# Second half of the down projection (`down12`): weight sums formed by accumulating DMAs, with scratch slots re-divided and remaining sums moved to VectorE

A Trainium2 kernel in Tile, reviewed for correctness before it was run.

## The reference

~~~python
import jax, jax.numpy as jnp
from jax import lax
import numpy as np
D_MODEL = 1024
BATCH = 1
SEQ = 1024
DEPTH = 1
DEC_BATCH = 8
DEC_SEQ = 16
PAST_LEN = 512
CHUNK = 64
MIX_WIDTH = D_MODEL
DN_WIDTH = MIX_WIDTH // 2
DN_HEADS = 4
DN_HEAD_DIM = DN_WIDTH // DN_HEADS
CONV_WIDTH = 4
CONV_CH = 3 * DN_WIDTH
POOL_WIDTH = MIX_WIDTH - DN_WIDTH
POOL_WINDOWS = (2, 4, 8, 16)
POOL_GROUPS = len(POOL_WINDOWS)
POOL_GROUP_DIM = POOL_WIDTH // POOL_GROUPS
POOL_HIST = max(POOL_WINDOWS) - 1
D_FF = 2816
N_IN = 4 * DN_WIDTH + 2 * DN_HEADS + POOL_WIDTH
EPS = 1e-6
kernel_name = "hybrid_deltanet_pool_macaron_step"
def rms_norm(x, w):
    x32 = x.astype(jnp.float32)
    y = x32 * lax.rsqrt(jnp.mean(x32 * x32, axis=-1, keepdims=True) + EPS)
    return (y * w.astype(jnp.float32)).astype(x.dtype)
def l2_norm(x):
    x32 = x.astype(jnp.float32)
    return x32 * lax.rsqrt(jnp.sum(x32 * x32, axis=-1, keepdims=True) + EPS)
def swiglu(x, w_gate, w_up, w_down):
    return (jax.nn.silu(x @ w_gate) * (x @ w_up)) @ w_down
def causal_dwconv(x, buf, w):
    L = x.shape[1]
    xpad = jnp.concatenate([buf.astype(x.dtype), x], axis=1)
    y = xpad[:, 0:L] * w[0]
    for j in range(1, CONV_WIDTH):
        y = y + xpad[:, j:j + L] * w[j]
    return y, xpad[:, -(CONV_WIDTH - 1):]
def gated_delta_rule(q, k, v, g, beta, s0, chunk):
    B, L, H, dk = q.shape
    dv = v.shape[-1]
    n = L // chunk
    f32 = jnp.float32
    def blocks(t):
        t = t.astype(f32).reshape((B, n, chunk) + t.shape[2:])
        return jnp.moveaxis(t, 2, 3)
    q, k, v, g, beta = blocks(q), blocks(k), blocks(v), blocks(g), blocks(beta)
    gc = jnp.cumsum(g, axis=-1)
    idx = jnp.arange(chunk)
    incl = idx[:, None] >= idx[None, :]
    strict = idx[:, None] > idx[None, :]
    decay = jnp.exp(jnp.where(incl, gc[..., :, None] - gc[..., None, :], -jnp.inf))
    kk = jnp.einsum('bnhid,bnhjd->bnhij', k, k)
    a_mat = jnp.where(strict, beta[..., :, None] * kk * decay, 0.0) + jnp.eye(chunk, dtype=f32)
    rhs = jnp.concatenate([v * beta[..., None], k * (beta * jnp.exp(gc))[..., None]], axis=-1)
    sol = lax.linalg.triangular_solve(a_mat, rhs, left_side=True, lower=True, unit_diagonal=True)
    u, w = sol[..., :dv], sol[..., dv:]
    qk = jnp.einsum('bnhid,bnhjd->bnhij', q, k) * decay
    g_last = gc[..., -1]
    q_dec = q * jnp.exp(gc)[..., None]
    k_dec = k * jnp.exp(g_last[..., None] - gc)[..., None]
    def step(S, xs):
        q_c, qk_c, u_c, w_c, k_c, gl = xs
        v_new = u_c - jnp.einsum('bhcd,bhde->bhce', w_c, S)
        o_c = jnp.einsum('bhcd,bhde->bhce', q_c, S) + jnp.einsum('bhij,bhje->bhie', qk_c, v_new)
        S = S * jnp.exp(gl)[..., None, None] + jnp.einsum('bhcd,bhce->bhde', k_c, v_new)
        return S, o_c
    xs = (jnp.moveaxis(q_dec, 1, 0), jnp.moveaxis(qk, 1, 0), jnp.moveaxis(u, 1, 0),
          jnp.moveaxis(w, 1, 0), jnp.moveaxis(k_dec, 1, 0), jnp.moveaxis(g_last, 1, 0))
    S, o = lax.scan(step, s0.astype(f32), xs)
    o = jnp.transpose(o, (1, 0, 3, 2, 4)).reshape(B, L, H, dv)
    return o, S
def multi_scale_pool(u, buf, w_pool, scale, pos0):
    B, L, _ = u.shape
    upad = jnp.concatenate([buf.astype(u.dtype), u], axis=1)
    cs = jnp.cumsum(upad.astype(jnp.float32), axis=1)
    cs = jnp.concatenate([jnp.zeros((B, 1, POOL_WIDTH), jnp.float32), cs], axis=1)
    pos = pos0 + jnp.arange(L)
    means = []
    for gi, win in enumerate(POOL_WINDOWS):
        sl = slice(gi * POOL_GROUP_DIM, (gi + 1) * POOL_GROUP_DIM)
        s = cs[:, POOL_HIST + 1:POOL_HIST + 1 + L, sl] - cs[:, POOL_HIST + 1 - win:POOL_HIST + 1 - win + L, sl]
        cnt = jnp.minimum(win, pos + 1).astype(jnp.float32)
        means.append(s / cnt[None, :, None])
    d = (jnp.concatenate(means, axis=-1) - u.astype(jnp.float32)).reshape(B, L, POOL_GROUPS, POOL_GROUP_DIM)
    z = jnp.einsum('blgc,gcd->blgd', d, w_pool.astype(jnp.float32)).reshape(B, L, POOL_WIDTH)
    z = z * scale.astype(jnp.float32)
    return z.astype(u.dtype), upad[:, -POOL_HIST:]
def mixer(h, w_in, conv_w, a_log, dt_bias, o_norm, w_pool, pool_scale, w_out,
          s0, conv_buf, pool_buf, pos0, chunk):
    B, L, _ = h.shape
    p = h @ w_in
    c1, c2, c3 = 3 * DN_WIDTH, 4 * DN_WIDTH, 4 * DN_WIDTH + DN_HEADS
    c4 = c3 + DN_HEADS
    qkv, gate, a, b, u = p[..., :c1], p[..., c1:c2], p[..., c2:c3], p[..., c3:c4], p[..., c4:]
    qkv, conv_new = causal_dwconv(qkv, conv_buf, conv_w)
    qkv = jax.nn.silu(qkv)
    q = qkv[..., :DN_WIDTH].reshape(B, L, DN_HEADS, DN_HEAD_DIM)
    k = qkv[..., DN_WIDTH:2 * DN_WIDTH].reshape(B, L, DN_HEADS, DN_HEAD_DIM)
    v = qkv[..., 2 * DN_WIDTH:].reshape(B, L, DN_HEADS, DN_HEAD_DIM)
    q = l2_norm(q) * (DN_HEAD_DIM ** -0.5)
    k = l2_norm(k)
    beta = jax.nn.sigmoid(b.astype(jnp.float32))
    g = -jnp.exp(a_log.astype(jnp.float32)) * jax.nn.softplus(a.astype(jnp.float32) + dt_bias.astype(jnp.float32))
    o, s_new = gated_delta_rule(q, k, v, g, beta, s0, chunk)
    o = rms_norm(o.astype(h.dtype), o_norm) * jax.nn.silu(gate.reshape(B, L, DN_HEADS, DN_HEAD_DIM))
    o = o.reshape(B, L, DN_WIDTH)
    z, pool_new = multi_scale_pool(u, pool_buf, w_pool, pool_scale, pos0)
    out = jnp.concatenate([o, z.astype(o.dtype)], axis=-1) @ w_out
    return out, s_new.astype(s0.dtype), conv_new, pool_new
def setup_inputs(seed: int = 0) -> dict:
    key = jax.random.key(seed)
    ks = jax.random.split(key, 24)
    f32 = jnp.float32
    nrm = lambda k, shape, s: jax.random.normal(k, shape, f32) * s
    dt = jnp.exp(jax.random.uniform(ks[10], (DEPTH, DN_HEADS), f32, np.log(1e-3), np.log(1e-1)))
    return {
        "x_prompt": nrm(ks[0], (BATCH, SEQ, D_MODEL), 1.0),
        "x_sample": nrm(ks[1], (DEC_BATCH, DEC_SEQ, D_MODEL), 1.0),
        "state_delta": nrm(ks[2], (DEPTH, DEC_BATCH, DN_HEADS, DN_HEAD_DIM, DN_HEAD_DIM), 0.05),
        "state_conv": nrm(ks[3], (DEPTH, DEC_BATCH, CONV_WIDTH - 1, CONV_CH), 1.0),
        "state_pool": nrm(ks[4], (DEPTH, DEC_BATCH, POOL_HIST, POOL_WIDTH), 1.0),
        "norm_ffn1": 1.0 + nrm(ks[5], (DEPTH, D_MODEL), 0.02),
        "w_ffn1_gate": nrm(ks[6], (DEPTH, D_MODEL, D_FF), D_MODEL ** -0.5),
        "w_ffn1_up": nrm(ks[7], (DEPTH, D_MODEL, D_FF), D_MODEL ** -0.5),
        "w_ffn1_down": nrm(ks[8], (DEPTH, D_FF, D_MODEL), D_FF ** -0.5),
        "norm_mix": 1.0 + nrm(ks[9], (DEPTH, D_MODEL), 0.02),
        "w_in": nrm(ks[11], (DEPTH, D_MODEL, N_IN), D_MODEL ** -0.5),
        "conv_w": nrm(ks[12], (DEPTH, CONV_WIDTH, CONV_CH), CONV_WIDTH ** -0.5),
        "a_log": jnp.log(jax.random.uniform(ks[13], (DEPTH, DN_HEADS), f32, 1.0, 16.0)),
        "dt_bias": dt + jnp.log(-jnp.expm1(-dt)),
        "o_norm": 1.0 + nrm(ks[14], (DEPTH, DN_HEAD_DIM), 0.02),
        "w_pool": nrm(ks[15], (DEPTH, POOL_GROUPS, POOL_GROUP_DIM, POOL_GROUP_DIM), POOL_GROUP_DIM ** -0.5),
        "pool_scale": 1.0 + nrm(ks[16], (DEPTH, POOL_WIDTH), 0.02),
        "w_out": nrm(ks[17], (DEPTH, MIX_WIDTH, D_MODEL), MIX_WIDTH ** -0.5),
        "norm_ffn2": 1.0 + nrm(ks[18], (DEPTH, D_MODEL), 0.02),
        "w_ffn2_gate": nrm(ks[19], (DEPTH, D_MODEL, D_FF), D_MODEL ** -0.5),
        "w_ffn2_up": nrm(ks[20], (DEPTH, D_MODEL, D_FF), D_MODEL ** -0.5),
        "w_ffn2_down": nrm(ks[21], (DEPTH, D_FF, D_MODEL), D_FF ** -0.5),
        "norm_final": 1.0 + nrm(ks[22], (D_MODEL,), 0.02),
    }
def reference(x_prompt, x_sample, state_delta, state_conv, state_pool,
              norm_ffn1, w_ffn1_gate, w_ffn1_up, w_ffn1_down, norm_mix, w_in, conv_w,
              a_log, dt_bias, o_norm, w_pool, pool_scale, w_out,
              norm_ffn2, w_ffn2_gate, w_ffn2_up, w_ffn2_down, norm_final):
    dt = x_prompt.dtype
    def layer(x, l, s0, conv_buf, pool_buf, pos0, chunk):
        x = x + 0.5 * swiglu(rms_norm(x, norm_ffn1[l]), w_ffn1_gate[l], w_ffn1_up[l], w_ffn1_down[l])
        m, s_new, conv_new, pool_new = mixer(rms_norm(x, norm_mix[l]), w_in[l], conv_w[l], a_log[l],
                                             dt_bias[l], o_norm[l], w_pool[l], pool_scale[l], w_out[l],
                                             s0, conv_buf, pool_buf, pos0, chunk)
        x = x + m
        x = x + 0.5 * swiglu(rms_norm(x, norm_ffn2[l]), w_ffn2_gate[l], w_ffn2_up[l], w_ffn2_down[l])
        return x, s_new, conv_new, pool_new
    xp = x_prompt
    p_delta, p_conv, p_pool = [], [], []
    for l in range(DEPTH):
        xp, s_new, c_new, q_new = layer(
            xp, l,
            jnp.zeros((BATCH, DN_HEADS, DN_HEAD_DIM, DN_HEAD_DIM), dt),
            jnp.zeros((BATCH, CONV_WIDTH - 1, CONV_CH), dt),
            jnp.zeros((BATCH, POOL_HIST, POOL_WIDTH), dt),
            0, CHUNK)
        p_delta.append(s_new); p_conv.append(c_new); p_pool.append(q_new)
    y_prompt = rms_norm(xp, norm_final)
    xs = x_sample
    s_delta, s_conv, s_pool = [], [], []
    for l in range(DEPTH):
        xs, s_new, c_new, q_new = layer(xs, l, state_delta[l], state_conv[l], state_pool[l],
                                        PAST_LEN, xs.shape[1])
        s_delta.append(s_new); s_conv.append(c_new); s_pool.append(q_new)
    y_sample = rms_norm(xs, norm_final)
    return (y_prompt, y_sample,
            jnp.stack(p_delta), jnp.stack(p_conv), jnp.stack(p_pool),
            jnp.stack(s_delta), jnp.stack(s_conv), jnp.stack(s_pool))
_drawn_inputs = setup_inputs
def setup_inputs(seed=0):
    import zlib
    import numpy as np
    out = dict(_drawn_inputs(seed))
    spreads = {}
    factors = {'norm_ffn1': 4.562,
     'o_norm': 8.0,
     'pool_scale': 5.667,
     'norm_ffn2': 8.0,
     'norm_final': 2.812}
    for name, (base, spread) in spreads.items():
        noise = np.random.default_rng([zlib.crc32(name.encode()), seed]).standard_normal(out[name].shape)
        drawn = base * np.exp(spread * noise) if base else spread * noise
        out[name] = __import__('jax').numpy.asarray(drawn.astype(out[name].dtype))
    for name, factor in factors.items():
        out[name] = (out[name] * factor).astype(out[name].dtype)
    return out
~~~

## The kernel before

This version passed the check below.

Parts that the change does not touch are left out, as marked.

~~~python
from contextlib import ExitStack
import concourse.bass as bass
import concourse.tile as tile
from concourse import mybir
from concourse._compat import with_exitstack
F32 = mybir.dt.float32
F32R = mybir.dt.float32r
AF = mybir.ActivationFunctionType
ALU = mybir.AluOpType
AX = mybir.AxisListType
P = 128
PRIO = 0
D = 1024
KT = D // P
DFF = 2816
NF = DFF // P
SEQ = 1024
NB, NS = 8, 16
TOK = SEQ + NB * NS
NH = 4
EPS = 1e-6
CHUNKS = [(0, 512), (512, 320), (832, 320)]
GROUPS = [(0, 4), (4, 3), (7, 4)]
ORDER = [2 * i + j for p, n in GROUPS for j in range(2) for i in range(p, p + n)]
HIST = 15
WINS = (2, 4, 8, 16)
C_ID, C_TRI, C_STRIL, C_TRIS, C_STRILS, C_BLK, C_M16, C_M32, C_M64, C_NBLK, C_LOW, C_LOWS = [i * P for i in range(12)]
C_E16 = 12 * P
C_IND = C_E16 + 16
C_REC = C_IND + 8
C_END = C_REC + 64
@with_exitstack
def trunk(ctx: ExitStack, tc: tile.TileContext, xin, s0, convst, poolst, cm_in, vec_in, small_in,
# ... lines 34 to 36 left out
    V, A, G, T, SY = nc.vector, nc.scalar, nc.gpsimd, nc.tensor, nc.sync
# ... lines 38 to 49 left out
    T = Products()
    const = ctx.enter_context(tc.tile_pool(name="const", bufs=1, side="left"))
    psum = ctx.enter_context(tc.tile_pool(name="psum", bufs=2, space=bass.MemoryType.PSUM))
    main = ctx.enter_context(tc.tile_pool(name="main", bufs=1, side="left"))
# ... lines 54 to 57 left out
    def pt(tag, shape=None):
        t = psum.tile([P, 512], F32, tag=tag, name=nm("ps_" + tag))
        return t
    vec = const.tile([P, 32 + 48 + 8 + 1], F32, tag="vec", name="vec")
    A.dma_start(vec, vec_in)
    ident = const.tile([P, P], F32, tag="ident", name="ident")
    ones = const.tile([P, P], F32, tag="ones", name="ones")
    V.memset(ones, 1.0)
    epst = const.tile([P, 1], F32, tag="epst", name="epst")
# ... lines 67 to 69 left out
    SIZE = {f"A{i}": 2048 for i in range(7)} | {f"B{i}": 2560 for i in range(7)} | {f"R{i}": 1024 for i in range(4)}
    SIZE |= {"Q": 2048} | {f"O{i}": 1024 for i in range(7)}
    SIZE |= {f"x{c}{i}": KT // 2 * n for c, (_, n) in enumerate(CHUNKS) for i in range(2)}
    def region(tag, dt=F32):
        return main.tile([P, SIZE[tag]], dt, tag=tag, name=nm(tag))
    for tag in SIZE:
        region(tag)
    X = [None] * 3
# ... lines 78 to 84 left out
    def xk(c, k):
        return X[c][k // 4][:, k % 4, :]
    class Slots:
        def __init__(self):
            self.mem, self.n = {}, {}
        def place(self, t, *items):
            o = 0
            for tag, cols, bufs in items:
# ... lines 93 to 96 left out
        def get(self, tag, *dims, slot=None):
            ring = self.mem[tag]
            if slot is None:
                slot = self.n.get(tag, 0)
                self.n[tag] = slot + 1
            size = 1
            for d in dims:
                size *= d
            t = ring[slot % len(ring)][:, :size]
            if len(dims) == 2:
                t = t.rearrange("p (a b) -> p a b", a=dims[0])
# ... lines 108 to 110 left out
    W = {}
    pending = []
    def pace(ins, most=1):
        with tc.issue_after(ins):
            for _ in range(min(most, len(pending))):
                pending.pop(0)()
    def weights(raws, splits):
        W.update(raws=raws, splits=splits, i=0)
    def load_unit(src, rows=None, e=None):
        return split_unit(fetch_unit(src, rows), e)
    def fetch_unit(src, rows=None, most=1):
        i = W["i"]
        W["i"] += 1
        m = len(rows) * P if rows else src.shape[-1]
        raw = region(W["raws"][i % len(W["raws"])])[:, :m]
        if rows:
            o = 0
# ... lines 128 to 150 left out
        T.matmul(out, wlo, mhi, start=False, stop=stop)
    def rstd_parts(c, tmp, r, fast=True, step=KT):
        o, n = CHUNKS[c]
        acc = None
        for k in range(KT):
            s = tmp("nacc" if k == 0 else "nsq")[:, :n]
            A.activation(s, xk(c, k), AF.Square)
            if acc is None:
                acc = s
            else:
                V.tensor_add(acc, acc, s)
            if (k + 1) % step == 0:
                yield
        if fast:
            yield from rstd_rest(n, acc, r)
        else:
            ss = pt("d")[:, :n]
            T.matmul(ss, ones, acc, start=True, stop=True)
            A.activation(r, ss, AF.Sqrt, bias=epst, scale=1.0 / D)
            V.reciprocal(r, r)
    def rstd_rest(n, accs, r):
        if not isinstance(accs, list):
            accs = [accs]
        at = [min(i, n - P) for i in range(0, n, P)]
        ss = pt("d")[:, :len(at)]
        for i, a in enumerate(at):
            for j, acc in enumerate(accs):
                T.matmul(ss[:, i:i + 1], acc[:, a:a + P], ones[:, 0:1], start=j == 0, stop=j == len(accs) - 1)
        rt = const.tile([P, 4], F32, tag="rt", name=nm("rt"), bufs=3)[:, :len(at)]
        V.tensor_scalar(rt, ss, 1.0 / D, EPS, ALU.mult, ALU.add)
        G.tensor_tensor(rt, rt, mhalf[:, :len(at)], ALU.pow)
        yield
        pr = pt("d")[:, :n]
        for i, a in enumerate(at):
            T.matmul(pr[:, a:a + P], rt[:, i:i + 1].to_broadcast([P, P]), ident, start=True, stop=True)
        A.copy(r, pr)
        return pr
    def rstd_of(c, tmp, r, fast):
        for _ in rstd_parts(c, tmp, r, fast):
            pass
        return r
    def scale_split(c, wi, hi, lo, tiles=range(KT)):
        for k in tiles:
            w = vec[:, wi * 8 + k:wi * 8 + k + 1]
            A.mul(hi[k], xk(c, k), w)
            V.scalar_tensor_tensor(lo[k], xk(c, k), w, hi[k].bitcast(F32), ALU.mult, ALU.subtract)
    def h_tiles(c):
        n = CHUNKS[c][1]
        t = [region(f"A{i}", F32R).rearrange("p (k n) -> p k n", n=n) for i in range(4)]
        return [[t[2 * j + k // 4][:, k % 4, :] for k in range(KT)] for j in range(2)]
    STEPS = "B11 B21 T2 T1 T3 T4 B22".split()
    DOWN = "T1 B11 B21 T2 B22 T3 T4".split()
    N = CHUNKS[1][1]
    N0 = CHUNKS[0][1]
    class Blocks:
        def __init__(self, ring):
            self.gs, self.ring, self.n = Slots(), ring, 0
        def piece(self, *src, more=None):
            m = src[0].shape[-1]
            t = region(self.ring[self.n % len(self.ring)], F32R)
            self.n += 1
            hi, lo = t[:, :m], t[:, 512:512 + m]
            if len(src) == 2:
                t = self.gs.get("s", m)
                G.tensor_add(t, *src)
                src = [t]
            src = src[0]
            if more:
                G.tensor_add(more[0], src, more[1])
            Blocks.high = A.copy(hi, src).ins
            Blocks.mark = V.tensor_sub(lo, src, hi.bitcast(F32)).ins
            return [x.rearrange("p (k c) -> p k c", c=P) for x in (hi, lo)]
        def product(self, ps, w, hs, start=True, stop=True):
            (whi, wlo), (hhi, hlo) = w, hs
            for k in range(len(hhi)):
                T.matmul(ps, whi[:, k, :], hhi[k], start=start and k == 0, stop=False, skip_group_check=True)
                T.matmul(ps, whi[:, k, :], hlo[k], start=False, stop=False, skip_group_check=True)
                T.matmul(ps, wlo[:, k, :], hhi[k], start=False, stop=stop and k == len(hhi) - 1, skip_group_check=True)
    def combine(l1, l2, r1, r2, put):
        put("B11", l1)
        V.tensor_sub(l1, l1, r1)
        yield
        put("T1", l1)
        yield
        put("B21", l2)
        V.tensor_sub(r1, r2, r1)
        yield
        put("B22", r2)
        yield
        V.scalar_tensor_tensor(r2, l1, -1.0, r2, ALU.mult, ALU.subtract)
        put("T2", r2)
        yield
        put("T3", r1)
        yield
        V.scalar_tensor_tensor(l2, r2, -1.0, l2, ALU.mult, ALU.subtract)
        put("T4", l2)
        yield
    def operands(wi, op):
        ns = Slots()
        ns.place(region("B6"), ("nacc", 512, 1), ("nsq", 512, 2), ("r", 512, 1))
        def split(name, src):
            t = region(f"B{STEPS.index(name)}", F32R)[:, :8 * N].rearrange("p (s k n) -> p s k n", s=2, k=4)
            A.copy(t[:, 0], src)
            V.tensor_sub(t[:, 1], src, t[:, 0].bitcast(F32))
            op[name] = [[t[:, s, k, :] for k in range(4)] for s in range(2)]
        (l1, l2), (r1, r2) = X[1], X[2]
        for c in (1, 2):
            r = ns.get("r", N)
            for _ in rstd_parts(c, lambda tag: ns.get(tag, 512), r):
                yield
            for k in range(KT):
                V.scalar_tensor_tensor(xk(c, k), xk(c, k), vec[:, wi * 8 + k:wi * 8 + k + 1], r, ALU.mult, ALU.mult)
                if k % 4 == 3:
                    yield
        yield from combine(l1, l2, r1, r2, split)
    def gate_up(wi, wg, wu, gk, H, RB, cs, ahead, norm, x0=None):
        bl = Blocks([f"O{i}" for i in range(7)])
        gs, piece, product = bl.gs, bl.piece, bl.product
        def load(f, most=1):
            raws = gs.get("raw", 1024), gs.get("raw", 1024)
            SY.dma_start(raws[0], wg[f])
            pace(SY.dma_start(raws[1], wu[f]).ins, most)
            return [r[:, i * 512:(i + 1) * 512] for r in raws for i in range(2)]
        rows, sums = {}, []
        def gated(f, c, t):
# ... lines 276 to 282 left out
            def put(name, src):
                j = DOWN.index(name)
                go = gs.get("go", 2, N)
                A.copy(go[:, 0], src)
                (V if name[0] == "B" else G).tensor_sub(go[:, 1], src, go[:, 0].bitcast(F32))
# ... lines 288 to 307 left out
        def temps():
            gs.place(region("x10"), ("p1", N, 4))
            gs.place(region("x11"), ("c2", N, 4))
            gs.place(region("x20", F32R), ("go", 2 * N, 2))
            gs.place(region("x21"), ("c3", N, 2), ("sum", 512, 1))
        def fifth(w):
            be, sm, c3 = pt("c")[:, :N], gs.get("sum", 512), gs.get("c3", N)
            product(be, piece(w[2], w[3], more=(sm, w[0])), op["T1"])
            A.mul(c3, be, -1.0)
            return c3, sm
        def left_gate(al, g1, g2):
            p1, ga = gs.get("p1", N), pt("b")[:, :N]
            w1 = piece(g1)
            product(al, w1, op["B11"])
            A.copy(p1, al)
            w2 = piece(g2)
            product(ga, w2, op["B21"])
            V.tensor_add(p1, p1, ga)
            A.activation(p1, p1, AF.Silu)
            return p1, w1, w2
        def right_gate(al, sm, g2, c3):
            c2, de = gs.get("c2", N), pt("d")[:, :N]
            product(al, piece(sm), op["T2"], False)
            V.tensor_sub(c2, al, c3)
            product(de, piece(sm, g2), op["B22"])
            V.tensor_add(c2, c2, de)
            A.activation(c2, c2, AF.Silu)
            return c2
        def right_up(f, al, g1, u1, c2, c3):
            product(al, piece(g1, u1), op["T3"], False)
            V.tensor_sub(c3, c3, al)
            V.tensor_mul(c2, c2, c3)
            gated(f, 2, c2)
        def left_up(f, al, w4, p1):
            product(al, w4, op["T4"], False)
            V.scalar_tensor_tensor(p1, al, -1.0, p1, ALU.mult, ALU.mult)
            gated(f, 1, p1)
        gs.place(region("Q"), ("raw", 1024, 1), ("s", 512, 2))
        for i in range(4):
            gs.place(region(f"R{i}"), ("raw", 1024, 1))
        op = {}
        build = operands(wi, op)
        def opening():
            raws = [gs.get("raw", 1024) for _ in range(4)]
            w = [[r[:, i * 512:(i + 1) * 512] for r in raws[2 * f:2 * f + 2] for i in range(2)] for f in range(2)]
            for i, (src, j) in enumerate(((wg, 0), (wu, 0), (wg, 1), (wu, 1))):
                for t in x0[1:3] if i == 1 else x0[i + (i > 0):][:1]:
                    t()
                SY.dma_start(w[0][j + 2 * (src is wu)], src[0][:, j * 512:(j + 1) * 512])
            SY.dma_start(ident, cm_in[:, :P])
            for src, raw in zip((wg, wu), raws[2:]):
                ins = SY.dma_start(raw, src[1]).ins
            pace(ins, len(pending))
# ... lines 361 to 363 left out
            for i, src in enumerate((g1, u1, g2, u2)):
                scale_split(0, wi, *H, range(2 * i, 2 * i + 1))
                if i % 2 == 0:
                    ws.append(piece(src))
                scale_split(0, wi, *H, range(2 * i + 1, 2 * i + 2))
                if i % 2 == 1:
                    ws.append(piece(src))
                    product(ps[0][0], ws[i - 1], H0[i // 2], i == 1, i == 3)
                    product(ps[0][1], ws[i], H0[i // 2], i == 1, i == 3)
            done = [gated0(f, *ps[f]) for f in range(2)]
            first = Blocks.high
            for i, src in enumerate(w[1]):
                w_ = piece(src)
                if i < 3:
                    with tc.issue_after(first):
                        next(norm, None)
                product(ps[1][i // 2], w_, H0[i % 2], i % 2 == 0, i % 2 == 1)
                if i == 2:
                    for _ in norm:
# ... lines 383 to 392 left out
        for f in range(2 if x0 else 0, ahead):
            g1, g2, u1, u2 = load(f)
            pg, pu = pt("b")[:, :N0], pt("a")[:, :N0]
            done = gated0(f, pg, pu)
            product(pg, piece(g1), H0[0], True, False)
            product(pg, piece(g2), H0[1], False, True)
            next(done)
            product(pu, piece(u1), H0[0], True, False)
            next(build, None)
            product(pu, piece(u2), H0[1], False, True)
            next(done)
            next(build, None)
# ... lines 405 to 407 left out
        for f in range(ahead, NF):
            g1, g2, u1, u2 = w = load(f)
            c3, sm = fifth(w)
            al = pt("a")[:, :N]
            p1, w1, w2 = left_gate(al, g1, g2)
            pg, pu = pt("b")[:, :N0], pt("c")[:, :N0]
            done = gated0(f, pg, pu)
            product(pg, w1, H0[0], True, False)
            product(pg, w2, H0[1], False, True)
            next(done)
            step()
            c2 = right_gate(al, sm, g2, c3)
            step()
            product(pu, piece(u1), H0[0], True, False)
            step()
            right_up(f, al, g1, u1, c2, c3)
            w4 = piece(u2)
            product(pu, w4, H0[1], False, True)
            next(done)
            step()
            left_up(f, al, w4, p1)
        yield
        last = None
        nxt = None
        for f in range(ahead):
            if not nxt:
                w = load(f, 2)
                nxt = w, fifth(w)
            (g1, g2, u1, u2), (c3, sm) = nxt
            al = pt("a")[:, :N]
            p1, _, _ = left_gate(al, g1, g2)
            if last:
                left_up(last[0], last[1], piece(last[2]), last[3])
            step()
            c2 = right_gate(al, sm, g2, c3)
            step()
            if f + 1 < ahead:
                w = load(f + 1, 2)
                nxt = w, fifth(w)
            right_up(f, al, g1, u1, c2, c3)
            last = f, al, u2, p1
            step()
        left_up(last[0], last[1], piece(last[2]), last[3])
    def down0(wd, parts, beside, done):
        weights(("R0", "R1", "R2"), (("O4", "O5"), ("O6", "O0"), ("O1", "O2")))
        units = []
        for j, (home, ask, most) in enumerate(parts):
            fs = list(home)
            at = sum(len(p[0]) for p in parts[:j])
            cuts = [(i, fs[i:i + 8]) for i in range(0, len(fs), 8)]
            for d in range(0, KT, 2):
                pair = (d, d + 1)
                both = d in (0, KT - 2)
                us = [(e, i, cut) for i, cut in cuts for e in pair] if both else [(e, i, cut) for e in pair for i, cut in cuts]
                units += [(j, e, at + i, i, cut, both) for e, i, cut in us]
        todo = iter(units)
        def more(most):
            for j, d, o, i, cut, both in todo:
                raw.append(fetch_unit(wd[d][:, o * P:(o + len(cut)) * P], most=most))
                return
        raw, ps, now = [], {}, -1
        for _ in W["raws"]:
            more(0)
        left = list(units)
        while left:
            u = [left.pop(0)]
            j, d, o, i, cut, both = u[0]
            if both:
                u.append(left.pop(0))
            if j != now:
                parts[j][1]()
                now = j
            home, _, most = parts[j]
            ws = {}
            for _, d, *_ in u:
                ws[d] = split_unit(raw.pop(0))
                more(most)
                if i == 0:
                    ps[d] = pt("d")[:, :N0]
            for k, f in enumerate(cut):
                for d, (whi, wlo) in ws.items():
                    mm3(ps[d], whi[:, k, :], wlo[:, k, :], home[f][:, :N0], home[f][:, N0:], i + k == 0, i + k == len(home) - 1)
            for d in ws:
                next(beside, None)
                next(beside, None)
                if i + len(cut) == len(home):
                    V.scalar_tensor_tensor(xk(0, d), ps[d], 0.5, xk(0, d), ALU.mult, ALU.add)
                    if j == len(parts) - 1 and done:
                        done(d)
        for _ in beside:
            pass
    def down12(wd, gk, op0, beside, done):
        bl = Blocks(["O3", "O4", "O0", "O1", "O2"])
        gs, piece, product = bl.gs, bl.piece, bl.product
        for tag in ("R0", "R1", "O5", "O6"):
            gs.place(region(tag), ("raw", 1024, 1))
        def temps(tag):
            for t in ("s", "sum"):
                gs.mem.pop(t, None)
            gs.place(region(tag), ("s", 512, 2), ("sum", 512, 2))
        ops = {0: op0}
        def ask(g, tags):
            q, n = GROUPS[g]
            op = ops[g] = {}
            for j, (name, tag) in enumerate(zip(DOWN, tags)):
                t = region(tag, F32R)
                op[name] = [[t[:, (2 * k + s) * N:(2 * k + s + 1) * N] for k in range(n)] for s in range(2)]
                for k in range(n):
                    pending.append(lambda t=t, j=j, k=k: SY.dma_start(
                        t[:, 2 * k * N:2 * (k + 1) * N].bitcast(F32), gk[2][q - AHEAD // 2 + k][j]))
        def load(g, d, most):
            q, n = GROUPS[g]
            o, m = 2 * q * P, n * P
            raws = gs.get("raw", 2 * m), gs.get("raw", 2 * m)
            SY.dma_start(raws[0], wd[d][:, o:o + 2 * m])
            pace(SY.dma_start(raws[1], wd[d + 4][:, o:o + 2 * m]).ins, most)
            return [r[:, i * m:(i + 1) * m] for r in raws for i in range(2)]
        def fifth(g, d, w):
            be, sm = pt("c")[:, :N], gs.get("sum", w[0].shape[-1])
            product(be, piece(w[2], w[3], more=(sm, w[0])), ops[g]["T1"], True, False)
            add(2, d + 4, be, -0.5)
            return be, sm
        def add(c, d, ps, by=0.5):
            V.scalar_tensor_tensor(xk(c, d), ps, by, xk(c, d), ALU.mult, ALU.add)
        def ended(g, c, d):
            if g == len(GROUPS) - 1 and done:
                done(c, d)
        def left_low(g, d, al, a22):
            product(al, piece(a22), ops[g]["T4"], False)
            add(1, d + 4, al, -0.5)
            ended(g, 1, d + 4)
        temps("Q")
        units = [(g, d) for g in range(len(GROUPS)) for d in range(4)]
        nxt = last = None
        ask(1, ["A5", "A0", "A1", "A2", "A3", "A4", "A6"])
        for u, (g, d) in enumerate(units):
            if not nxt:
                w = load(g, d, 6)
                nxt = w, fifth(g, d, w)
            (a11, a12, a21, a22), (be, sm) = nxt
            op = ops[g]
            al, ga = pt("a")[:, :N], pt("b")[:, :N]
            product(al, piece(a11), op["B11"])
            add(1, d, al)
            product(ga, piece(a12), op["B21"])
            next(beside, None)
            if last:
                left_low(*last)
            if u == 4:
                ask(2, [f"B{i}" for i in range(7)])
            product(al, piece(sm), op["T2"], False)
            add(1, d, ga)
            ended(g, 1, d)
            add(2, d, al)
            product(be, piece(sm, a12), op["B22"], False)
            add(2, d, be)
            ended(g, 2, d)
            next(beside, None)
            if u + 1 < len(units):
                g2, d2 = units[u + 1]
                if g2 == 2 and g == 1:
                    temps("A5")
                w = load(g2, d2, 6 if g2 == 0 else 10)
                if g2 != g:
                    rest()
                nxt = w, fifth(g2, d2, w)
            product(al, piece(a11, a21), op["T3"], False)
            add(2, d + 4, al, -0.5)
            ended(g, 2, d + 4)
            next(beside, None)
            last = g, d, al, a22
        left_low(*last)
        for _ in beside:
            pass
    AHEAD = 8
    def half_step(wi, wg, wu, gk):
        first = wi == 0
        src = xin if first else x_keep
        x_new(0)
        x0 = []
        for k, m in ((0, 1), (1, 1), (2, 2), (4, 2), (6, 2)):
            x0.append(lambda k=k, m=m: SY.dma_start(
                X[0][k // 4][:, k % 4:k % 4 + m, :].rearrange("p k n -> p (k n)"), src[:, k * N0:(k + m) * N0]))
        H = h_tiles(0)
        cs = Slots()
        cs.place(region("A4"), ("sg", N0, 2), ("su", N0, 1), ("rb", N0, 1))
        cs.place(region("A5", F32R), ("go", 2 * N0, 2))
        ns = Slots()
        ns.place(region("A6"), ("nacc", 512, 1), ("nsq", 512, 2))
        RB = cs.get("rb", N0)
        norm = rstd_parts(0, lambda tag: ns.get(tag, 512), RB, True, 4)
        if first:
            for c in (1, 2):
                x_new(c)
                pending.append(lambda c=c: x_dma(c, xin))
        else:
            for t in x0:
                t()
            for c in (1, 2):
                x_dma(c, x_keep, True)
            scale_split(0, wi, *H)
        run = gate_up(wi, wg, wu, gk, H, RB, cs, AHEAD, norm, x0 if first else None)
        next(run)
        homes.clear()
        fetch(0, gk[0], ORDER[:14], *[f"A{i}" for i in range(7)])
        for _ in run:
            pass
        rest()
    def downs(wd, gk, src, done0=None, after=lambda c: (), done12=None):
        op0, stage = {}, []
        def first():
            for q in range(AHEAD // 2):
                t = region(f"x{1 + q // 2}{q % 2}")
                SY.dma_start(t, gk[1][q])
                stage.append([t[:, i * N:(i + 1) * N] for i in range(4)])
            for i, name in enumerate(DOWN):
                t = region(f"B{i}", F32R)
                op0[name] = [[t[:, (2 * k + s) * N:(2 * k + s + 1) * N] for k in range(4)] for s in range(2)]
        def sums():
            for q in range(AHEAD // 2):
                def put(name, src):
                    hi, lo = [op0[name][s][q] for s in range(2)]
# ... lines 630 to 635 left out
        def ask():
# ... lines 637 to 639 left out
            for c in (1, 2):
                x_new(c)
                fetch_x(c, src)
        down0(wd, [(home, first, 0), (second, ask, 2)], sums(), done0)
        rest()
        down12(wd, gk, op0, iter(after(0)), done12)
        ends = [iter(after(c)) for c in (2, 1)]
        while ends:
            ends = [e for e in ends if next(e, e) is not e]
    homes = {}
    def fetch(c, gk, rows, *where):
        out = homes.setdefault(c, {})
        n = 2 * CHUNKS[c][1]
        left = list(rows)
        for tag in where:
            t = region(tag, F32R)
            for i in range(min(SIZE[tag] // n, len(left))):
                f = left.pop(0)
                out[f] = t[:, i * n:(i + 1) * n]
                pending.append(lambda f=f: SY.dma_start(out[f].bitcast(F32), gk[f]))
        assert not left
    def fetch_x(c, dram):
        o, n = CHUNKS[c][0] * KT, KT // 2 * CHUNKS[c][1]
# ... lines 663 to 668 left out
    downs(wd1, g_keep, xin)
    weights(("R0", "R1", "O5"), (("O2", "O3"), ("O4", "O6"), ("O0", "O1")))
    ms = Slots()
    mt = ms.get
    WIDE = HIST + 512 + NB * (HIST + NS)
    cm = region("Q")[:, :C_END]
    SY.dma_start(cm, cm_in)
    def cmat(c):
        return cm[:, c:c + P]
    ms.place(region("A4"), ("raw", WIDE, 2), ("ss", 32, 2), ("sss", 32, 2), ("ucar", 60, 1), ("cst", 288, 1))
    ms.place(region("A5"), ("Xs", 768, 1), ("DT", 512, 1), ("MV", 512, 1), ("DTs", P, 1), ("Vns", P, 1))
    ms.place(region("A6"), ("z", WIDE, 1), ("Vc", 64, 1), ("Uc", 64, 1), ("tu", 64, 1), ("wpl", P, 1), ("sso", 1, 8), ("tt", 1, 8),
             ("half", 8, 1), ("small", 8, 1), ("nega", NH, 1), ("cout", 36, 1), ("Xss", 192, 1), ("Vc", 64, 1), ("vn", P, 2),
             ("sc", 120, 2), ("av", 80, 1), ("gm", 32, 1))
    ms.place(region("R2"), ("eglS", 32, 1), ("scout", 288, 1), ("Vcs", 16, 2), ("Ucs", 16, 1), ("tus", 16, 1))
    ms.place(region("R3"), ("big", 1024, 1))
    ms.place(region("B0"), ("k", 640, 1), ("q", 640, 1), ("gate", 640, 2))
    ms.place(region("B6"), ("k", 640, 1), ("q", 640, 1), ("kd", 512, 2), ("r", P, 1), ("rs", P, 1))
    ms.place(region("B1"), ("Vn", 512, 2), ("Tt", 512, 1), ("merge", 512, 1), ("U", 512, 1))
    ms.place(region("B2"), ("U", 512, 1), ("v", 640, 1), ("rstd", 640, 1), ("S", P, 5), ("vns", P, 1))
    ms.place(region("B3", F32R), ("ozh", 640, 1), ("ozl", 640, 1), ("omh", 640, 1), ("oml", 640, 1))
    ms.place(region("B5"), ("vs", 512, 2), ("AT", 512, 2), ("osb", P, 4))
    rb = mt("rstd", 640)
    small = mt("small", 8)
# ... lines 693 to 708 left out
    wab = const.tile([P, KT, 16], F32R, tag="wab", name="wab")
    A.copy(wab[:, :, 0:8], wabr)
    V.tensor_sub(wab[:, :, 8:16], wabr, wab[:, :, 0:8].bitcast(F32))
    S = [None] * NH
# ... lines 713 to 715 left out
    R = [mt("big", 512), rb[:, :320], rb[:, 320:]]
    ROWS = ((0, 1, 2, 0), (1, 0, 2, 1))
    def mix_block(blk, hb, extra, zrow):
# ... lines 719 to 721 left out
        H = [hb[c] for c in chunks]
        RS = R[0] if blk == 0 else rb
# ... lines 724 to 732 left out
        def decays():
# ... lines 734 to 751 left out
            V.tensor_add(b_, av[:, :, 4:8], av[:, :, 12:16])
            V.tensor_tensor(a_, a_, bc(small[:, 0:NH]), ALU.add)
            e_ = col(2)
            V.scalar_tensor_tensor(e_, a_, -1.0, a_, ALU.mult, ALU.min)
            A.activation(e_, e_, AF.Exp)
            A.activation(e_, e_, AF.Ln, bias=1.0)
            V.scalar_tensor_tensor(a_, a_, 0.0, e_, ALU.max, ALU.add)
            V.tensor_tensor(a_, a_, bc(nega), ALU.mult)
            A.activation(b_, b_, AF.Exp, scale=-1.0)
            V.tensor_scalar(b_, b_, 1.0, None, ALU.add)
            V.reciprocal(b_, b_)
            yield 7
# ... lines 764 to 800 left out
        def conv_proj(j, h):
# ... lines 802 to 814 left out
            for t in range(1, 4):
                V.scalar_tensor_tensor(y[:, :512], raw[:, t:t + 512], cw[:, t:t + 1], y[:, :512], ALU.mult, ALU.add)
            G.tensor_copy(cout[:, ti, :], raw[:, 512:515])
            if blk == 1:
                ys = y[:, 512:640].rearrange("p (b t) -> p b t", b=NB)
                A.mul(ys, sv[:, :, 0:16], cw[:, 0:1])
                for t in range(1, 4):
                    V.scalar_tensor_tensor(ys, sv[:, :, t:t + 16], cw[:, t:t + 1], ys, ALU.mult, ALU.add)
                G.tensor_copy(scout[:, ti], sv[:, :, 16:19])
            A.activation(y[:, :nt], y[:, :nt], AF.Silu)
# ... lines 825 to 847 left out
        def prework(h, q, k, v, samp):
            c0, n, u0 = (512, 1, 4) if samp else (0, 4, 0)
            tri = cmat(C_TRIS if samp else C_TRI)
            low = cmat(C_LOWS if samp else C_LOW)
            kc = [k[:, c0 + u * P:c0 + (u + 1) * P] for u in range(n)]
            qc = [q[:, c0 + u * P:c0 + (u + 1) * P] for u in range(n)]
# ... lines 854 to 867 left out
            DT = get("DT", n, P)
            for u in range(n):
                i = (u0 + u) * 4 + h
                V.scalar_tensor_tensor(DT[:, u], pg[:, u], gc[:, i:i + 1], low, ALU.subtract, ALU.min)
            A.activation(DT, DT, AF.Exp)
            A.activation(U, pg, AF.Exp)
            V.tensor_scalar(ssk, ssk, EPS, None, ALU.add)
            V.reciprocal(c_, ssk)
            V.tensor_tensor(c_, c_, beta[:, u0:u0 + n, h], ALU.mult)
# ... lines 877 to 898 left out
            G.tensor_tensor(qv, qv, U, ALU.mult)
            V.tensor_scalar(epsq, ssq, EPS, P * EPS, ALU.add, ALU.mult)
            yield 1.5
            pv = p3(n)
# ... lines 903 to 908 left out
            Vc = get("Vc", n, 16)
            V.tensor_reduce(Vc, DT.rearrange("p u (b i) -> p u i b", b=8), AX.X, ALU.add)
            return dict(kc=kc, qc=qc, kd=kd, vs=vs, AT=AT, c=c_, epsq=epsq, n=n, u0=u0, c0=c0, Vn=Vn, Vc=Vc, U=U)
        def inverse(pw):
# ... lines 913 to 933 left out
            for m in range(15):
                w = 15 - m
                if n == 1:
                    V.scalar_tensor_tensor(Uc[:, 0, m + 1:], xrow(0, m), Uc[:, 0, m:m + 1], Uc[:, 0, m + 1:], ALU.mult, ALU.add)
                else:
                    V.tensor_tensor(tu[:, :n, :w], xrow(slice(None), m), Uc[:, :, m:m + 1].to_broadcast([P, n, w]), ALU.mult)
                    V.tensor_tensor(Uc[:, :, m + 1:], Uc[:, :, m + 1:], tu[:, :n, :w], ALU.add)
            U = pw["U"]
            for u in range(n):
# ... lines 943 to 992 left out
        def out_unit(h, pw, u, po, gate):
# ... lines 994 to 996 left out
            A.copy(osb, po)
            V.scalar_tensor_tensor(t, sso, 1.0 / P, pw["epsq"][:, u:u + 1], ALU.mult, ALU.add)
            G.tensor_tensor(t, t, half[:, 4:5], ALU.pow)
            A.mul(osb, osb, t)
# ... lines 1001 to 1006 left out
        def chain(h, pw, gate):
            n = pw["n"]
            done = []
            for u in range(n):
# ... lines 1011 to 1014 left out
                else:
                    pk = pt("c")[:, :P]
                    T.matmul(pk, pw["kc"][u], Sh, start=True, stop=True)
                    r = mt("r", P)
                    V.scalar_tensor_tensor(r, pk, negegc[:, i:i + 1], pw["vs"][:, u], ALU.mult, ALU.add)
                yield 0.5
                pv = pt("c")[:, :P]
# ... lines 1022 to 1030 left out
                else:
                    V.scalar_tensor_tensor(Sn, Sh, egl[:, i:i + 1], pS, ALU.mult, ALU.add)
                po = pt("c")[:, :P]
                if Sh is not None:
# ... lines 1035 to 1048 left out
        def chain_sample(h, pw, gate):
# ... lines 1050 to 1064 left out
            r = mt("rs", P)
            V.scalar_tensor_tensor(r, pk, negegc[:, i:i + 1], pw["vs"][:, 0], ALU.mult, ALU.add)
            yield 0.5
            pv = pt("c")[:, :P]
# ... lines 1069 to 1102 left out
        def means(g):
# ... lines 1104 to 1122 left out
            for src, base, dst, L in parts:
# ... lines 1124 to 1126 left out
                while w_ < win_:
                    have -= w_
                    V.tensor_tensor(buf[:, :, :have], cur[:, :, w_:w_ + have], cur[:, :, :have], ALU.add)
                    cur, w_ = buf, 2 * w_
                sm = cur[:, :, have - L:have]
                if blk == 0:
                    rec = cm[:, C_REC + g * 16:C_REC + g * 16 + 16]
                    V.tensor_tensor(sm[:, 0, 0:16], sm[:, 0, 0:16], rec, ALU.mult)
                V.scalar_tensor_tensor(dst, sm, 1.0 / win_, src[:, :, HIST:], ALU.mult, ALU.subtract)
            wpl = mt("wpl", P)
            SY.dma_start(wpl, wpool_in[g])
# ... lines 1138 to 1218 left out
    def spill():
        x_dma(0, x_keep, True)
        kept.update(ms_extra(region("x00"), 640))
        xs = region("x01")
        ms.place(xs, ("S8", 1024, 1), ("kds", P, 2), ("vss", P, 2), ("ATs", P, 2), ("Us", P, 2))
        yield 0
    def task(name):
# ... lines 1226 to 1279 left out
    cur = None
    left = list(urgent)
    while left or fill or live or cur:
        for n in [n for n in left if all(i in done for i in after[n])]:
            left.remove(n)
            live[n] = [max([done[i] for i in after[n]] + [0]), None]
        if cur is None and fill and all(i in done for i in after[fill[0]]):
# ... lines 1287 to 1294 left out
        else:
            raise AssertionError((left[:9], fill[:3]))
        T.t = max(T.t, e[0])
        if e[1] is None:
# ... lines 1299 to 1319 left out
    def square(c, d):
        n = CHUNKS[c][1]
        if not squares:
            nt[0] = Slots()
            nt[0].place(region("R3"), ("nacc", 512, 1), ("nsq", 512, 1))
        if c and 1 not in nt:
            nt[1] = nt[2] = Slots()
            nt[1].place(region("A0"), ("nacc", N, 2), ("nsq", N, 4))
        t = nt[c].get("nsq" if c in squares else "nacc", n)
        A.activation(t, xk(c, d), AF.Square)
# ... lines 1330 to 1335 left out
    def final(c):
# ... lines 1337 to 1348 left out
        for k in range(KT):
# ... lines 1350 to 1355 left out
            else:
                with tc.issue_after(Blocks.mark):
                    V.scalar_tensor_tensor(x, x, w, r, ALU.mult, ALU.mult)
            (A if last and (k in pool or c == 1 and k % 2) else SY).dma_start(y_out[:, o * KT + k * n:o * KT + (k + 1) * n], x)
# ... lines 1360 to 1379 left out
_OUTS = [("y", (P, KT * TOK)), ("pdelta", (NH, P, P)), ("pconv", (P, 36)), ("ppool", (P, 60)),
         ("sdelta", (NH, P, NB * P)), ("sconv", (P, 12 * NB * 3)), ("spool", (4, P, NB * HIST))]
def kernel(**inputs):
# ... lines 1383 to 1418 left out
    args = [nc.dram_tensor(k, v.shape, mybir.dt.from_np(v.dtype), kind="ExternalInput").ap() for k, v in arrays.items()]
    args += [nc.dram_tensor("out_" + k, s, F32, kind="ExternalOutput").ap() for k, s in _OUTS]
    args.append(nc.dram_tensor("x_keep", (P, KT * TOK), F32, kind="Internal").ap())
    n0, n = CHUNKS[0][1], CHUNKS[1][1]
    args += [nc.dram_tensor(f"g_keep{i}", shape, F32, kind="Internal").ap()
# ... lines 1424 to 1442 left out
~~~

## The change

The seven-product scheme in `down12` needs the weight sums a21+a22 and a11+a21 for every unit. The change builds both with pairs of GpSimd-queue DMAs, a plain load followed by one with `accum_op=ALU.add`, so that no compute engine adds them. `Blocks` takes an engine argument, so the sums that remain in `down12` run on VectorE while `gate_up` stays on GpSimd. The 2048-column scratch region is re-divided into `s`, `sum`, `low` and `left`, 512 columns each, to hold the preloaded sums.

~~~diff
--- before.py
+++ after.py
@@ -202,22 +202,22 @@
     DOWN = "T1 B11 B21 T2 B22 T3 T4".split()
     N = CHUNKS[1][1]
     N0 = CHUNKS[0][1]
     class Blocks:
-        def __init__(self, ring):
-            self.gs, self.ring, self.n = Slots(), ring, 0
+        def __init__(self, ring, e=G):
+            self.gs, self.ring, self.n, self.e = Slots(), ring, 0, e
         def piece(self, *src, more=None):
             m = src[0].shape[-1]
             t = region(self.ring[self.n % len(self.ring)], F32R)
             self.n += 1
             hi, lo = t[:, :m], t[:, 512:512 + m]
             if len(src) == 2:
                 t = self.gs.get("s", m)
-                G.tensor_add(t, *src)
+                self.e.tensor_add(t, *src)
                 src = [t]
             src = src[0]
             if more:
-                G.tensor_add(more[0], src, more[1])
+                self.e.tensor_add(more[0], src, more[1])
             Blocks.high = A.copy(hi, src).ins
             Blocks.mark = V.tensor_sub(lo, src, hi.bitcast(F32)).ins
             return [x.rearrange("p (k c) -> p k c", c=P) for x in (hi, lo)]
         def product(self, ps, w, hs, start=True, stop=True):
@@ -496,16 +496,16 @@
                         done(d)
         for _ in beside:
             pass
     def down12(wd, gk, op0, beside, done):
-        bl = Blocks(["O3", "O4", "O0", "O1", "O2"])
+        bl = Blocks(["O3", "O4", "O0", "O1", "O2"], V)
         gs, piece, product = bl.gs, bl.piece, bl.product
         for tag in ("R0", "R1", "O5", "O6"):
             gs.place(region(tag), ("raw", 1024, 1))
         def temps(tag):
-            for t in ("s", "sum"):
+            for t in ("s", "sum", "low", "left"):
                 gs.mem.pop(t, None)
-            gs.place(region(tag), ("s", 512, 2), ("sum", 512, 2))
+            gs.place(region(tag), ("s", 512, 1), ("sum", 512, 1), ("low", 512, 1), ("left", 512, 1))
         ops = {0: op0}
         def ask(g, tags):
             q, n = GROUPS[g]
             op = ops[g] = {}
@@ -520,12 +520,17 @@
             o, m = 2 * q * P, n * P
             raws = gs.get("raw", 2 * m), gs.get("raw", 2 * m)
             SY.dma_start(raws[0], wd[d][:, o:o + 2 * m])
             pace(SY.dma_start(raws[1], wd[d + 4][:, o:o + 2 * m]).ins, most)
-            return [r[:, i * m:(i + 1) * m] for r in raws for i in range(2)]
+            low, left = gs.get("low", m), gs.get("left", m)
+            G.dma_start(low, wd[d + 4][:, o:o + m])
+            G.dma_start(low, wd[d + 4][:, o + m:o + 2 * m], accum_op=ALU.add)
+            G.dma_start(left, wd[d + 4][:, o:o + m])
+            G.dma_start(left, wd[d][:, o:o + m], accum_op=ALU.add)
+            return [r[:, i * m:(i + 1) * m] for r in raws for i in range(2)] + [low, left]
         def fifth(g, d, w):
             be, sm = pt("c")[:, :N], gs.get("sum", w[0].shape[-1])
-            product(be, piece(w[2], w[3], more=(sm, w[0])), ops[g]["T1"], True, False)
+            product(be, piece(w[4], more=(sm, w[0])), ops[g]["T1"], True, False)
             add(2, d + 4, be, -0.5)
             return be, sm
         def add(c, d, ps, by=0.5):
             V.scalar_tensor_tensor(xk(c, d), ps, by, xk(c, d), ALU.mult, ALU.add)
@@ -543,9 +548,9 @@
         for u, (g, d) in enumerate(units):
             if not nxt:
                 w = load(g, d, 6)
                 nxt = w, fifth(g, d, w)
-            (a11, a12, a21, a22), (be, sm) = nxt
+            (a11, a12, a21, a22, _, left), (be, sm) = nxt
             op = ops[g]
             al, ga = pt("a")[:, :N], pt("b")[:, :N]
             product(al, piece(a11), op["B11"])
             add(1, d, al)
@@ -570,9 +575,9 @@
                 w = load(g2, d2, 6 if g2 == 0 else 10)
                 if g2 != g:
                     rest()
                 nxt = w, fifth(g2, d2, w)
-            product(al, piece(a11, a21), op["T3"], False)
+            product(al, piece(left), op["T3"], False)
             add(2, d + 4, al, -0.5)
             ended(g, 2, d + 4)
             next(beside, None)
             last = g, d, al, a22
~~~

## The check

The check is the build for the chip, then a run in the instruction-level simulator with its race detector on. The run must end, and the outputs must be finite and agree with the reference within bounds. The ways it can end:

A. it passes
B. a data race: two accesses to the same memory (SBUF, PSUM or DRAM) that nothing orders, a PSUM bank conflict among them
C. a semaphore race: a wait that different increments can meet, or an increment or clear that is not ordered with a wait and can change what the wait sees
D. deadlock or hang: instructions wait on each other for ever, whether the build finds the cycle, the simulator stops, or the run times out
E. NaN or inf turns up in an output or on the way
F. wrong values: finite, but they differ from the reference by more than the check allows
G. a read of memory that was never written or still holds another tile's data, or an access out of bounds
H. the build refuses the kernel: no space, an operand or instruction that the hardware rules do not allow, or a check of the builder such as low-precision accumulation
I. the chip stops the program with an error

## The review, before the run

**Algebra and indices.** `load` returns a11, a12 from `wd[d]` and a21, a22 from `wd[d + 4]`. `low` receives `wd[d + 4][:, o:o + m]` plus `wd[d + 4][:, o + m:o + 2 * m]`, which is a21+a22. `left` receives `wd[d + 4][:, o:o + m]` plus `wd[d][:, o:o + m]`, which is a21+a11. Both match the operands of the old `piece(w[2], w[3])` and `piece(a11, a21)`. `w[4]` is `low`, and the six-way unpack matches the list.

**Space.** `m` is 512, 384 and 512 for the three groups. Four slots of 512 fill Q and A5, each 2048 columns, exactly. The columns read are always written, so no uninitialised read appears.

**DMA legality and order.** Accumulating DMAs must come from GpSimd, and these do. The Trainium skill's page "DMA: Bandwidth & Descriptors" says an accumulate must wait for the earlier DMA's semaphore. Both DMAs write the same tile slice, so Tile sees a write after a write and supplies the wait. The data is fp32 throughout, with no cast. The remaining risk is low.

**Ring depths, in traced order.** `Slots.get` returns `ring[slot % len(ring)]`, a slice of one long-lived tile. A ring of length 1 therefore hands out the same bytes on every call. Tile orders accesses as the code writes them and does not rename these slices.

- `s`: written and consumed inside one `piece` call. One slot is enough.
- `sum`: unit u reads `sm` in `piece(sm)` and `piece(sm, a12)`. Both are written before `fifth(g2, d2, w)` writes the next sum. One slot is enough.
- `low`: written in `load` and read in the `fifth` that follows at once. One slot is enough.
- `raw`: four slots, two per load. Unit u's a11 and a22 survive the load of u+1, including the late `left_low` read of a22 in the next trip, which comes before the load of u+2.
- `left`: unit u's slice is filled by the load for u, which runs during trip u-1 for u > 0. Trip u then runs `w = load(g2, d2, ...)` for u+1, and only afterwards `product(al, piece(left), op["T3"], False)`. With `("left", 512, 1)`, the load for u+1 writes the bytes that trip u has yet to read.

**Trace of `left`.** At u=0, `load(0, 0)` writes Q's `left` with a11+a21 of d=0. Later in that trip, `load(0, 1)` gets the same slice and overwrites it with the sum for d=1. `piece(left)` comes next and depends on those DMAs, so it waits for them and splits the d=1 sum. The product is accumulated into `al` of d=0.

The units are 3 groups × 4 = 12. At u=7, `temps("A5")` moves the next slot to another region, so its old `left` in Q survives. At u=11 there is no next load. The other ten units, 0–6 and 8–10, multiply T3 by the next unit's weights. At u=3 the first 384 columns come from group 1 and the last 128 stay from group 0.

The bad product goes into `add(2, d + 4, al, -0.5)`. It stays in `al` for T4 and so also enters `add(1, d + 4, al, -0.5)`. Feature tiles 4–7 of chunks 1 and 2 are wrong by whole products of unrelated weight blocks, far above rounding. Chunk 2 includes the 128 sample tokens. The values stay finite.

**Why nothing stops earlier.** Tile orders the overwrite after unit u-1's read and before unit u's read, so there is no race. The bytes belong to the current Q or A5 tile and are written, so there is no stale-tile read.

**Deadlock.** A5's old tile is group 1's T1. Its last reader, `fifth(1, 3, w)`, is traced before `temps("A5")`. The GpSimd DMAs wait on earlier readers and earlier writes of their slots, so no cycle forms.

**VectorE sums.** All operands are SBUF tiles starting at partition 0. `gate_up` keeps the default `e=G`.

The place that deserves the least trust is the single `left` slot, prefetched one unit ahead of its use.

Chances: A 4%, B 4%, C 1%, D 2%, E 1%, F 84%, G 1%, H 2%, I 1%.
Forecast: F.

## The result

The version gave wrong values.

~~~text
output 0 (1, 1024, 1024): relative error 8.619e-01 (under 2e-2 is asked for); farthest at (0, 742, 751): -10.702591896057129 for 9.245831489562988
output 1 (8, 16, 1024): relative error 1.262e+00 (under 2e-2 is asked for); farthest at (4, 8, 648): -15.759577751159668 for 4.889146327972412
output 2 (1, 1, 4, 128, 128): relative error 1.136e+00 (under 2e-2 is asked for); farthest at (0, 0, 1, 61, 124): 1.8900965452194214 for 0.1782309114933014
output 3 (1, 1, 3, 1536): relative error 9.669e-01 (under 2e-2 is asked for); farthest at (0, 0, 1, 1130): 2.0585529804229736 for -1.618391513824463
output 4 (1, 1, 15, 512): relative error 9.572e-01 (under 2e-2 is asked for); farthest at (0, 0, 1, 287): 2.6382389068603516 for -2.270293712615967
output 5 (1, 8, 4, 128, 128): relative error 1.131e+00 (under 2e-2 is asked for); farthest at (0, 6, 3, 109, 124): -0.03109823167324066 for 1.6918580532073975
output 6 (1, 8, 3, 1536): relative error 9.531e-01 (under 2e-2 is asked for); farthest at (0, 4, 0, 983): -1.680362582206726 for 2.5038936138153076
output 7 (1, 8, 15, 512): relative error 9.567e-01 (under 2e-2 is asked for); farthest at (0, 0, 1, 169): -1.9345005750656128 for 2.1843342781066895
~~~

## The repair

A later version passed the same check. Against the failing version:

~~~diff
--- before.py
+++ after.py
@@ -515,24 +515,29 @@
                 for k in range(n):
                     pending.append(lambda t=t, j=j, k=k: SY.dma_start(
                         t[:, 2 * k * N:2 * (k + 1) * N].bitcast(F32), gk[2][q - AHEAD // 2 + k][j]))
         def load(g, d, most):
             q, n = GROUPS[g]
             o, m = 2 * q * P, n * P
             raws = gs.get("raw", 2 * m), gs.get("raw", 2 * m)
             SY.dma_start(raws[0], wd[d][:, o:o + 2 * m])
             pace(SY.dma_start(raws[1], wd[d + 4][:, o:o + 2 * m]).ins, most)
-            low, left = gs.get("low", m), gs.get("left", m)
-            G.dma_start(low, wd[d + 4][:, o:o + m])
-            G.dma_start(low, wd[d + 4][:, o + m:o + 2 * m], accum_op=ALU.add)
-            G.dma_start(left, wd[d + 4][:, o:o + m])
-            G.dma_start(left, wd[d][:, o:o + m], accum_op=ALU.add)
-            return [r[:, i * m:(i + 1) * m] for r in raws for i in range(2)] + [low, left]
+            low = summed("low", m, wd[d + 4][:, o:o + m], wd[d + 4][:, o + m:o + 2 * m])
+            return [r[:, i * m:(i + 1) * m] for r in raws for i in range(2)] + [low]
+        def summed(tag, m, one, other):
+            t = gs.get(tag, m)
+            G.dma_start(t, one)
+            G.dma_start(t, other, accum_op=ALU.add)
+            return t
+        def left_sum(g, d):
+            q, n = GROUPS[g]
+            o, m = 2 * q * P, n * P
+            return summed("left", m, wd[d + 4][:, o:o + m], wd[d][:, o:o + m])
         def fifth(g, d, w):
             be, sm = pt("c")[:, :N], gs.get("sum", w[0].shape[-1])
             product(be, piece(w[4], more=(sm, w[0])), ops[g]["T1"], True, False)
             add(2, d + 4, be, -0.5)
             return be, sm
         def add(c, d, ps, by=0.5):
             V.scalar_tensor_tensor(xk(c, d), ps, by, xk(c, d), ALU.mult, ALU.add)
         def ended(g, c, d):
             if g == len(GROUPS) - 1 and done:
@@ -542,20 +547,21 @@
             add(1, d + 4, al, -0.5)
             ended(g, 1, d + 4)
         temps("Q")
         units = [(g, d) for g in range(len(GROUPS)) for d in range(4)]
         nxt = last = None
         ask(1, ["A5", "A0", "A1", "A2", "A3", "A4", "A6"])
         for u, (g, d) in enumerate(units):
             if not nxt:
                 w = load(g, d, 6)
+                left = left_sum(g, d)
                 nxt = w, fifth(g, d, w)
-            (a11, a12, a21, a22, _, left), (be, sm) = nxt
+            (a11, a12, a21, a22, _), (be, sm) = nxt
             op = ops[g]
             al, ga = pt("a")[:, :N], pt("b")[:, :N]
             product(al, piece(a11), op["B11"])
             add(1, d, al)
             product(ga, piece(a12), op["B21"])
             next(beside, None)
             if last:
                 left_low(*last)
             if u == 4:
@@ -571,18 +577,20 @@
             if u + 1 < len(units):
                 g2, d2 = units[u + 1]
                 if g2 == 2 and g == 1:
                     temps("A5")
                 w = load(g2, d2, 6 if g2 == 0 else 10)
                 if g2 != g:
                     rest()
                 nxt = w, fifth(g2, d2, w)
             product(al, piece(left), op["T3"], False)
+            if u + 1 < len(units):
+                left = left_sum(*units[u + 1])
             add(2, d + 4, al, -0.5)
             ended(g, 2, d + 4)
             next(beside, None)
             last = g, d, al, a22
         left_low(*last)
         for _ in beside:
             pass
     AHEAD = 8
     def half_step(wi, wg, wu, gk):
~~~

## Which parts matter

Each of these was run through the same check:

- only the part of the repair at lines 524 to 529 (from `low, left = gs.get("low", m), gs.get("left", m)`) of the failing version: was refused by the build ("ValueError: not enough values to unpack (expected 6, got 5) /   line 1436, in kernel: trunk(tc, *args) /   line 679, in trunk: downs(wd1, g_keep, xin)")
- the repair without its part at lines 551 to 552 (from `nxt = w, fifth(g, d, w)`) of the failing version: was refused by the build ("ValueError: not enough values to unpack (expected 6, got 5) /   line 1438, in kernel: trunk(tc, *args) /   line 681, in trunk: downs(wd1, g_keep, xin)")
- the repair without its part at lines 580 to 580 (from `add(2, d + 4, al, -0.5)`) of the failing version: gave wrong values ("output 0 (1, 1024, 1024): relative error 8.747e-01 (under 2e-2 is asked for); farthest at (0, 995, 871): 14.086731910705566 for -6.119544506072998 / output 1 (8, 16, 1024): relative error 1.282e+00 (under 2e-2 is asked for); farthest at (3, 6, 958): 14.200541496276855 for -6.52748966217041 / output 2 (1, 1, 4, 128, 128): relative error 1.131e+00 (under 2e-2 is asked for); farthest at (0, 0, 3, 111, 124): 1.1703263521194458 for -0.015950791537761688")

## Why

**The fault.** The sum a11+a21 for one unit sits in a ring of length 1 that is refilled one unit too early. `temps` gives `("left", 512, 1)`. `Slots.get` returns `ring[slot % len(ring)]`, so every call of `gs.get("left", m)` within one region takes its columns from the start of the same slot. `load` fills them:

`G.dma_start(left, wd[d + 4][:, o:o + m])`
`G.dma_start(left, wd[d][:, o:o + m], accum_op=ALU.add)`

Apart from the first, each load runs one trip ahead. In trip u the code first executes `w = load(g2, d2, 6 if g2 == 0 else 10)` for unit u+1. Only then does it execute `product(al, piece(left), op["T3"], False)` for unit u. The Python name `left` still belongs to unit u, but its bytes hold the sum of unit u+1.

In trip 0, the load for unit 0 writes a11+a21 of d=0. The load for unit 1 overwrites it, and `piece(left)` then splits the sum for d=1. The product goes into `al` of d=0.

There are 12 units. Trip 7 escapes, because `temps("A5")` moves the new slot elsewhere. Trip 11 escapes, because it loads nothing more. The other ten trips, 0–6 and 8–10, use a wrong T3 weight; trip 3 does so in its first 384 columns, since group 1's sums are that wide.

`add(2, d + 4, al, -0.5)` puts the bad product into feature tiles 4–7 of chunk 2. It stays in `al` through T4, so `add(1, d + 4, al, -0.5)` puts it into chunk 1. The reported extremes fit:

- (0, 742, 751) is token 742, in chunk 1, feature tile 5.
- (4, 8, 648) is a sample token, in chunk 2, feature tile 5.

The mixer reads the damaged x after `downs(wd1, g_keep, xin)`, so outputs 2 to 7 are wrong as well.

Every access is ordered in traced order: overwrite, then read. The bytes are written and belong to the current tile. Hence no race and no stale-tile report, only wrong finite numbers.

**The repair.** `load` no longer touches `left`. `left_sum` is called once before the first unit, and afterwards by

`if u + 1 < len(units):`
`left = left_sum(*units[u + 1])`

placed after `product(al, piece(left), op["T3"], False)`. The refill now follows the last read of the old sum in code order, and Tile makes the DMA wait for that read. This cures the fault, with the ring still one slot deep.

**What the part runs show.** Without the lines after the T3 product, the values are wrong again, for another reason: `left` then keeps unit 0's sum and is never refilled. The deferred refill is therefore needed in this repair. The other two part runs stopped at "not enough values to unpack (expected 6, got 5)". That comes from a five-item list meeting the six-name unpack and says nothing about the data.

**What had no part in it.** The passing version keeps `("s", 512, 1)`, `("sum", 512, 1)`, `("low", 512, 1)`, the `V` argument of `Blocks`, and the accumulating DMAs. The helper `summed` factors out the `gs.get` and the two DMAs.

**Not settled.** Apart from the factoring, the passing repair changes only when `left` is filled; no run changed only the depth of the ring. Splitting `left` before the next `load` should also work, as should a second slot if space were found; both are not run. The share of the error due to each trip was not measured.

## On a chip

It would do the same harm on a chip: the semaphores would enforce the same order, so ten of the twelve units would multiply T3 by the next unit's weights (unit 3 in three of its four blocks) and return finite wrong values with no error. This rests on the code and on the simulator's result; no chip run is shown.

## The review in hindsight

The review was right in both cause and letter. The deciding step was to compare ring depth with lifetime for each tag, in the order in which the code is traced: "Trip u then runs `w = load(g2, d2, ...)` for u+1, and only afterwards `product(al, piece(left), op["T3"], False)`." It did not pass `left` along with `low`, which is filled in the same function and has the same depth but is read in the `fifth` that follows at once.

It also closed the competing letters from the same trace. The overwrite is ordered before the read, which removes the race, and the bytes are written and belong to the current tile, which removes the stale read. Its predicted locations, feature tiles 4–7 of chunks 1 and 2, agree with the farthest elements of outputs 0 and 1.

The repair bears out its clearance of `s`, `sum` and `low`, which keep one slot each in the passing version. It did not say that the error of the first down projection would reach the mixer's state outputs, but that does not affect the forecast.

## What to carry to other kernels

When a change moves a value's production into a prefetch, count how many copies are alive between the new write and the last read, and compare that with the ring depth of its tag. Do this for each tag separately: here `low` was safe with one slot and `left` was not, though one function filled both. Automatic ordering on a hand-sliced ring preserves the order in which the code is written, so a refill written before the read gives ordered but wrong data; here nothing in the run but the comparison with the reference caught it.
